# A change to a kernel

A Trainium2 kernel in Tile. Each change is traced through the code before it is run; then its result is given, and at the end why.

## The inputs

From the reference program:

~~~python
D_MODEL = 1024
BATCH = 1
SEQ = 256
DEPTH = 2
GRID_W = 64
CTX_LEN = 256
NORM_EPS = 1e-6
N_MOD = 6
D_RNN = 1024
LRU_HEADS = 16
LRU_BW = D_RNN // LRU_HEADS
LRU_C = 8.0
CONV_W = 4
CONV_LEFT = 2
RET_HEADS = 8
RET_DK = 64
RET_DV = 128
RET_CHUNK = 128
ATT_HEADS = 16
ATT_KV_HEADS = 4
ATT_HD = 64
ATT_WIN = 128
ATT_BLOCK = 128
ROPE_BASE = 10000.0
N_GROUPS = 4
EXPERTS_PER_GROUP = 8
N_EXPERTS = N_GROUPS * EXPERTS_PER_GROUP
TOP_K = 2
D_EXPERT = 512
MOE_BLOCK = 128
N_BRANCHES = 3
IN_SPLITS = (D_RNN, D_RNN, RET_HEADS * RET_DK, RET_HEADS * RET_DK, RET_HEADS * RET_DV,
             RET_HEADS * RET_DV, ATT_HEADS * ATT_HD, ATT_KV_HEADS * ATT_HD, ATT_KV_HEADS * ATT_HD,
             N_BRANCHES * D_MODEL)
D_IN = sum(IN_SPLITS)
CTX_STATE_PARTS = (0, 3, 4, 7, 8)
kernel_name = 'hybrid_lru_retention_swa_hmoe_dit'
~~~

The reference program's inputs, by name, type and shape:

~~~text
x: float32 [1, 256, 1024]
c: float32 [1, 1024]
ctx: float32 [1, 256, 1024]
c_ctx: float32 [1024]
w_mod: float32 [2, 1024, 6144]
b_mod: float32 [2, 6144]
norm1_g: float32 [2, 1024]
norm2_g: float32 [2, 1024]
w_in: float32 [2, 1024, 9728]
lru_conv_w: float32 [2, 4, 1024]
lru_conv_b: float32 [2, 1024]
lru_wa: float32 [2, 2, 16, 64, 64]
lru_ba: float32 [2, 2, 1024]
lru_wx: float32 [2, 2, 16, 64, 64]
lru_bx: float32 [2, 2, 1024]
lru_lambda: float32 [2, 2, 1024]
ret_lambda: float32 [2, 2, 8]
attn_sink: float32 [2, 16]
w_branch_a: float32 [2, 1024, 1024]
w_branch_b: float32 [2, 1024, 1024]
w_branch_c: float32 [2, 1024, 1024]
w_out: float32 [2, 1024, 1024]
router_group_w: float32 [2, 1024, 4]
router_group_b: float32 [2, 4]
router_expert_w: float32 [2, 1024, 32]
router_expert_b: float32 [2, 32]
expert_w_gate: float32 [2, 32, 1024, 512]
expert_w_up: float32 [2, 32, 1024, 512]
expert_w_down: float32 [2, 32, 512, 1024]
final_norm_g: float32 [1024]
~~~

## The kernel

This version passes the check below. Parts that the changes do not touch are left out, as marked.

~~~python
import collections
import math
from contextlib import ExitStack
import numpy as np
import concourse.bass as bass
import concourse.tile as tile
from concourse import mybir
from concourse._compat import with_exitstack
F32 = mybir.dt.float32
F32R = mybir.dt.float32r
I32 = mybir.dt.int32
AF = mybir.ActivationFunctionType
ALU = mybir.AluOpType
AX = mybir.AxisListType
P = 128
D = 1024
KT = D // P
SEG = 256
# ... lines 19 to 23 left out
NE = 32
DE = 512
CAP = 64
# ... lines 27 to 30 left out
def _const_table():
    f32 = np.float32
    cols, at = [], {}
    def put(name, a):
        a = np.asarray(a, f32).reshape(P, -1)
        at[name] = (sum(c.shape[1] for c in cols), a.shape[1])
# ... lines 37 to 43 left out
    base = np.where((dd < 32)[:, None], row[None, :], col[None, :]).astype(f32)
# ... lines 45 to 66 left out
    put("io", np.broadcast_to(np.arange(1, CAP + 1)[None, :], (P, CAP)))
    put("ip", (p % CAP + 1)[:, None])
    return np.ascontiguousarray(np.concatenate(cols, axis=1)), at
@with_exitstack
def body(ctx: ExitStack, tc: tile.TileContext, A, cst, at, out):
    nc = tc.nc
    sb = ctx.enter_context(tc.tile_pool(name="sb", bufs=1))
    psp = ctx.enter_context(tc.tile_pool(name="psp", bufs=8, space=bass.MemoryType.PSUM))
    BUFS = {"uT": 4, "yhl": 4, "y32": 2, "mg": 2, "raw": 2, "ws": 6, "dc": 1, "t4": 7, "t2": 11, "da": 1}
    SIZE = {"uT": 2048, "yhl": 2048, "y32": 2048, "mg": 2048, "raw": 2048, "ws": 1024, "dc": 2048, "t4": 1024,
            "t2": 512, "da": 640}
    cnt = [0]
    def T(tag, shape, dt=F32, name=None):
        cnt[0] += 1
        n = int(np.prod(shape[1:]))
        if tag in BUFS:
            assert n <= SIZE[tag], (tag, shape)
            return sb.tile(list(shape), dt, tag=tag, bufs=BUFS[tag], name=f"{name or tag}_{cnt[0]}",
                           padded_shape=[P, *shape[1:]] if shape[0] != P else None)
        return sb.tile(list(shape), dt, tag=tag, name=f"{name or tag}_{cnt[0]}")
    def S(shape, dt=F32, name="sm", bufs=2):
        cnt[0] += 1
        return sb.tile(list(shape), dt, tag=name, bufs=bufs, name=f"{name}_{cnt[0]}")
    def PS(shape, name="ps"):
        cnt[0] += 1
        return psp.tile(list(shape), F32, tag="ps", bufs=8, name=f"{name}_{cnt[0]}")
# ... lines 93 to 123 left out
    hd = tc.dram_tile([SEG, D], F32, name="h_dram")
    hx = tc.dram_tile([2 * SEG, D], F32, name="h_mid_dram")
    def src_rows(L, t):
        if L == 0:
            return A["ctx"][0, t * P:(t + 1) * P] if t < 2 else A["x"][0, (t - 2) * P:(t - 1) * P]
        return hd[(t - 2) * P:(t - 1) * P]
    class Dense:
        def __init__(self, seq):
            self.seq, self.at, self.raws, self.parts, self.held = seq, 0, {}, {}, 0
        def halves(self, i, kh):
            self.load(i)
            raw = self.raws[i][:, 4 * kh:4 * kh + 4]
            hi = T("ws", [P, 4, 256], F32R, name="whi")
            lo = T("ws", [P, 4, 256], F32R, name="wlo")
# ... lines 138 to 144 left out
        def load(self, upto):
            for i in range(len(self.raws), min(upto + 1, len(self.seq))):
                w2d, c0 = self.seq[i]
                self.raws[i] = T("raw", [P, 8, 256])
                nc.sync.dma_start(self.raws[i], w2d[:, c0:c0 + 256].rearrange("(k p) n -> p k n", p=P))
# ... lines 150 to 153 left out
        def ahead(self):
            self.load(self.at + 1)
            self.split(self.at)
        def step(self):
# ... lines 158 to 160 left out
            self.load(i + 2)
            self.split(i + 1)
            return self.parts[i]
        def T(self, x, n0, n1):
            xhi, xlo = x
            his, los = self.step()
            ps = [PS([P, n1 - n0], "pT") for _ in range(2)]
            for kh in range(2):
                for j in range(2):
                    for k in range(4):
                        kk = 4 * kh + k
                        wh, wl = his[kh][:, k, j * P:(j + 1) * P], los[kh][:, k, j * P:(j + 1) * P]
                        pe.matmul(ps[j], wh, xhi(kk)[:, n0:n1], start=kk == 0, stop=False)
                        pe.matmul(ps[j], wh, xlo(kk)[:, n0:n1], start=False, stop=False)
                        pe.matmul(ps[j], wl, xhi(kk)[:, n0:n1], start=False, stop=kk == 7)
                    tick()
            return ps
        def first(self, x):
            xhi, xlo = x
            self.load(1)
            ps = [[PS([P, 512], "pT") for _ in range(2)] for _ in range(2)]
            for kh in range(2):
# ... lines 183 to 185 left out
                for c in range(2):
                    hi = T("ws", [P, 4, 256], F32R, name="whi")
                    lo = T("ws", [P, 4, 256], F32R, name="wlo")
# ... lines 189 to 191 left out
                if kh:
                    self.at = 2
                    self.parts = {0: None, 1: None}
                    self.load(3)
# ... lines 196 to 208 left out
        def N(self, x, t0, t1):
# ... lines 210 to 212 left out
            for b in range(t0 // 2, t1 // 2):
# ... lines 214 to 225 left out
    def dense_list(L):
        w, seq = A["w_in"][L], []
# ... lines 228 to 232 left out
        def br(x, nm):
            return [s for dc in range(4) for s in ((w, C_GATE + D * x + 256 * dc), (A[nm][L], 256 * dc))]
# ... lines 235 to 239 left out
        return seq + [(A["w_out"][L], 256 * n) for n in range(4)]
# ... lines 241 to 244 left out
    nc.sync.dma_start(craw[:, 0], A["c"].rearrange("b (p k) -> p (b k)", k=8))
    nc.sync.dma_start(craw[:, 1], A["c_ctx"].rearrange("(p k) -> p k", k=8))
# ... lines 247 to 250 left out
    hs = {}
    for t in range(4):
        hs[t] = T("t4", [P, D], name="h0")
        nc.sync.dma_start(hs[t], src_rows(0, t))
    def load_mod0(i, half, kq, tag):
        w = T(tag, [P, 4, 512], name="wmod")
        nc.sync.dma_start(w, A["w_mod"][0, :, i * D + 512 * half:i * D + 512 * half + 512]
                          .rearrange("(p k) n -> p k n", k=8)[:, 4 * kq:4 * kq + 4])
        return w
    def load_mod(L, i, kq, tag):
        w = T(tag, [P, 2, D], name="wmod")
        nc.sync.dma_start(w, A["w_mod"][L, :, i * D:(i + 1) * D]
                          .rearrange("(p k) n -> p k n", k=8)[:, 2 * kq:2 * kq + 2])
        return w
    def load_bias(L, i):
        bt = T("t2", [P, SEG], name="bmod")
        pool.memset(bt, 0.0)
        for m in range(2):
            src = A["b_mod"][L, i * D:(i + 1) * D]
# ... lines 270 to 276 left out
    rows, lam_all = [T("t2", [96, P], name="rows") for _ in range(DEPTH)], T("t2", [P, 64], name="lam")
    sinkb = sb.tile([P, 32], F32, tag="sinkb", name="sinkb")
    def load_small(n):
        if n == 2:
            for dst, nm in ((lam_all[:, 32:64], "ret_lambda"), (sinkb, "attn_sink")):
                nc.sync.dma_start(dst, bass.AP(tensor=A[nm].tensor, offset=A[nm].offset, ap=[[0, P], [1, 32]]))
            return
        L = 0 if n < 2 else 1
        for o, nr, nm in (((0, 8, "norm1_g"), (8, 32, "lru_conv_w"), (40, 8, "lru_conv_b")) if n == 0 else
# ... lines 286 to 288 left out
            src = A[nm][L] if len(A[nm].shape) == 2 else A[nm][L].rearrange("j d -> (j d)")
            nc.sync.dma_start(rows[L][o:o + nr, :], src.rearrange("(r c) -> r c", c=P))
    for n, tag in enumerate(["yhl"] * 4 + ["y32"] * 2 + ["mg"] * 2):
        half, i, kq = n // 4, 1 - n // 2 % 2, n % 2
        wmod[i, half, kq] = load_mod0(i, half, kq, tag)
# ... lines 294 to 297 left out
        if n in (3, 5):
            dns[0].load(n // 2 - 1)
    vec = []
    def vectors(L):
        ps = PS([P, 96])
# ... lines 303 to 340 left out
    mod_d = [[tc.dram_tile([2, D], F32, name=f"modd{L}_{i}") for i in range(6)] for L in range(DEPTH)]
    modT = [[None] * 6 for _ in range(DEPTH)]
    def mod_vec(L, i):
        ps = PS([P, SEG], "psmod")
        bt = None
        for kh in range(2):
            ws = [load_mod(L, i, 2 * kh + n, "mg") for n in range(2)]
# ... lines 348 to 350 left out
            for k in range(4):
                for g in range(4):
                    tc.keep_in_program_order(
                        pe.matmul(ps[32 * g:32 * g + 32], sT[:, 4 * kh + k], ws[k // 2][:, k % 2, g * SEG:(g + 1) * SEG],
# ... lines 355 to 371 left out
    def mod_half(half):
        pss = [PS([P, P], "psmod") for _ in range(2)]
        for i in (1, 0):
            for kq in range(2):
                w = wmod.pop((i, half, kq))
                for k in range(4):
                    for g in range(4):
                        pe.matmul(pss[i][32 * g:32 * g + 32], sT[:, 4 * kq + k], w[:, k, g * P:(g + 1) * P],
                                  start=kq + k == 0, stop=kq == 1 and k == 3, tile_position=(0, 32 * g))
# ... lines 381 to 389 left out
    def bcast(dst, dram_row):
        nc.sync.dma_start(dst, bass.AP(tensor=dram_row.tensor, offset=dram_row.offset, ap=[[0, P], [1, D]]))
    soon, pend, fills, ticks, rate = collections.deque(), collections.deque(), [iter(())], [0], [1.0]
    def tick():
# ... lines 394 to 396 left out
        for _ in range(int(ticks[0] * rate[0]) - int((ticks[0] - 1) * rate[0])):
# ... lines 398 to 406 left out
    def staged(units, step):
# ... lines 408 to 411 left out
        return [[f for _, _, f in sorted(rows[n], key=lambda r: r[:2])] for n in range(min(rows), max(rows) + 1)]
# ... lines 413 to 418 left out
    def rope_T(ps, scale, n0, kind, name, then=None, dst=None):
        x = T("t2", [P, 512], name=name) if dst is None else dst
        act.activation(x[:, n0:], ps, AF.Copy, scale=scale)
        def rest():
            pr = PS([P, SEG], "prot")
            pe.matmul(pr, C("rot" + kind), x[:, SEG:], start=True, stop=True)
            tmp = T("t2", [P, SEG], name="rtmp")
            dve.tensor_mul(tmp, pr, C("sin" + kind))
            dve.tensor_mul(x[:, SEG:], x[:, SEG:], C("cos" + kind))
            dve.tensor_add(x[:, SEG:], x[:, SEG:], tmp)
# ... lines 429 to 432 left out
    def rms_scale(x, junk):
# ... lines 434 to 436 left out
        rsqrt(rs, ss, 1.0 / D, 1)
        return rs
    def norm1(L, hs):
        xs = {}
        xt = [T("uT", [P, 2, D], name="xn") for _ in range(2)]
        rs = {}
        xs = {t: xt[t // 2][:, t % 2] for t in range(4)}
        if L:
            s4, r4 = S([P, 4, 2], name="n1s", bufs=1), S([P, 4, 1], name="n1r", bufs=1)
            for n in range(2):
                cc = slice(512 * n, 512 * n + 512)
                for t in range(4):
                    act.activation(xs[t][:, cc], hs[t][:, cc], AF.Square, accum_out=s4[:, t, n:n + 1])
            for b in range(2):
                sl = slice(2 * b, 2 * b + 2)
                dve.tensor_reduce(r4[:, sl], s4[:, sl], axis=AX.X, op=ALU.add)
                rsqrt(r4[:, sl], r4[:, sl], 1.0 / D, 2)
            for t in range(4):
                tc.keep_in_program_order(dve.tensor_scalar(xs[t], hs[t], r4[:, t], None, op0=ALU.mult))
        for t in range(0 if L else 5):
            if t < 4:
                rs[t] = rms_scale(hs[t], xs[t])
            if t:
                if t % 2:
                    act.activation(xs[t - 1], hs[t - 1], AF.Copy, scale=rs[t - 1])
                else:
                    dve.tensor_scalar(xs[t - 1], hs[t - 1], rs[t - 1], None, op0=ALU.mult)
        hi, lo = [], []
        for _ in range(2):
            hi.append(T("uT", [P, 4, 512], F32R, name="uhi"))
            lo.append(T("uT", [P, 4, 512], F32R, name="ulo"))
        us, early = {}, modT[L][0] is None
        pss = [PS([P, 4, P], "psu") for _ in range(8)]
# ... lines 470 to 506 left out
    def load_lru_w(L, c):
# ... lines 508 to 512 left out
        for di in range(2):
            for ty, nm in enumerate(("lru_wa", "lru_wx")):
                for par in range(2):
                    nc.sync.dma_start(
                        wb[64 * par:64 * par + 64, :, 2 * di + ty, 64 * par:64 * par + 64],
                        A[nm][L, di, 4 * c + par:4 * c + 4:2].rearrange("k i j -> i k j"))
    def lru(L, dn, u, q0, between):
        vt = vec[L]
        y = [T("y32", [P, 4, 512], name="ya") for _ in range(2)]
# ... lines 522 to 525 left out
    def lru_block(L, dn, x, q0, vt, y, c):
        px, py = dn.first(x) if dn.at == 0 and q0 == 0 else (dn.T(x, 0, 512), None)
# ... lines 528 to 563 left out
        py = py or dn.T(x, q0, 512)
# ... lines 565 to 577 left out
        def scan(kk):
            Tt, Q, G = st["T"], st["Q"], st["G"]
            k, hs = 2 * c + kk, []
            for di in range(2):
# ... lines 582 to 592 left out
                hs.append(h)
            dve.tensor_add(hs[0][:, q0:], hs[0][:, q0:], hs[1][:, q0:])
            dve.scalar_tensor_tensor(y[k // 4][:, k % 4, q0:], hs[0][:, q0:], 0.25, ges[kk], op0=ALU.mult, op1=ALU.mult)
# ... lines 596 to 601 left out
    def retention(L, dn, x, q0):
        t0 = q0 // P
        s0 = q0 // SEG
        nt = 4 - t0
        z, mf, mb = C("z"), C("mf"), C("mb")
        st, H = {}, [{} for _ in range(8)]
# ... lines 608 to 641 left out
        def value(h, ts):
# ... lines 643 to 645 left out
            for t in ts:
                ops = [(d["sA"][:, jt, (t - t0) * P:(t - t0 + 1) * P], jt) for jt in range(2)]
# ... lines 648 to 651 left out
        def norm(h):
# ... lines 653 to 656 left out
            for t in range(t0, 4):
                dve.bn_stats(st6[:, t], py[:, t])
                dve.bn_aggr(mv[:, t], st6[:, t])
            rsqrt(rs[:, t0:], mv[:, t0:, 1:2], 1.0, nt)
            sgh = d["sg"][:, :, hh * P:(hh + 1) * P]
            yc = T("t2", [P, 4, P], name="ryc")
            dve.tensor_sub(yc[:, t0:], py[:, t0:], mv[:, t0:, 0:1].to_broadcast([P, nt, P]))
            dve.tensor_mul(sgh, sgh, rs[:, t0:].to_broadcast([P, nt, P]))
            dve.tensor_mul(sgh, sgh, yc[:, t0:])
        def put(h):
            d, hh = H[h], h % 2
            if "y" not in st:
                st["y"] = [T("y32", [P, 4, 512], name="yb") for _ in range(2)]
            pt = PS([P, 4, P], "pryT")
            for t in range(t0, 4):
                pe.transpose(pt[:, t], d["sg"][:, t - t0, hh * P:(hh + 1) * P], ident)
            act.activation(st["y"][h // 4][:, h % 4, q0:], pt[:, t0:].rearrange("p t n -> p (t n)"), AF.Copy, scale=0.5)
# ... lines 674 to 679 left out
        def keys(c):
            pk = dn.T(x, 0, 512)
            kt = T("t4", [P, 2, 512], name="rk2") if L else [T("t2", [P, 512], name="rk") for _ in range(2)]
# ... lines 683 to 692 left out
        def gates(pr):
            sg = T("t2", [P, 2, 256], name="rg") if L else T("t4", [P, 4, 256], name="rg")
            for b, ps in enumerate(dn.N(x, t0, 4)):
# ... lines 696 to 714 left out
    def attention(L, dn, x, q0):
        t0 = q0 // P
        pk = dn.T(x, 0, 512)
        ks, ys, Q = [], {}, [None] * 4
        def stack(kr, i):
# ... lines 720 to 722 left out
            else:
                kk = [T("t4", [P, 2, 512], F32R, name="ak2") for _ in range(2)]
# ... lines 725 to 734 left out
        for b, ps in enumerate(dn.N(x, 0, 4)):
# ... lines 736 to 783 left out
        def put(G, g, s):
            if "y" not in ys:
                ys["y"] = [T("y32", [P, 4, 512], name="yc") for _ in range(2)]
# ... lines 787 to 800 left out
        for g in range(4):
            for s in range(q0 // SEG, 2):
                G = {}
                for hg in range(4):
                    ds = [{} for _ in range(1 if s == 0 else 2)]
                    def val(G=G, ds=ds, g=g, hg=hg, s=s):
                        value(G, [[ds[0]["pT"][:, 2 * i + kt] for kt in range(2)] for i in range(2)] if s == 0
                              else [[d["pT"][:, kt] for kt in range(4)] for d in ds], g, hg)
                    for i, d in enumerate(ds):
                        more = []
                        if i == len(ds) - 1:
# ... lines 812 to 862 left out
    def out_proj(L, dn, mm, q0, ex):
        t0 = q0 // P
        m2 = T("mg", [P, 2, D], name="mod2")
        for m in range(2 if L == 0 else 1):
            bcast(m2[:, m], mod_d[L][2][m])
        a2 = T("mg", [P, 2, D], name="a2")
        g2 = T("t4", [P, D], name="g2")
        bcast(g2, A["norm2_g"][L])
# ... lines 871 to 873 left out
        hs, vs, ss = {}, {}, S([P, 4, 4], name="vss", bufs=1)
        for t in range(t0, 4):
            hs[t] = T("t4", [P, D], name="h")
            nc.sync.dma_start(hs[t], src_rows(L, t))
        if L == 0:
            v01 = T("uT", [P, 2, D], name="v01")
            vs = {t: v01[:, t] for t in range(2)}
        vs.update((t, T("t4", [P, D], name="v")) for t in (2, 3))
        for nch in range(4):
            ps = dn.N(mm, t0, 4)
            if nch < 2:
                ex.load((7 if nch else 3) if L else (5 if nch else 1))
            for b in range(t0 // 2, 2):
                for i in range(2):
                    t = 2 * b + i
                    tmp = T("t2", [P, 256], name="otmp")
                    cc = slice(256 * nch, 256 * nch + 256)
                    dve.scalar_tensor_tensor(tmp, ps[b - t0 // 2][:, i], 0.5, m2[:, 1 - b, cc], op0=ALU.mult, op1=ALU.mult)
                    dve.tensor_add(hs[t][:, cc], hs[t][:, cc], tmp)
                    q = slice(32 * nch, 32 * nch + 32)
                    dve.tensor_mul(by_block(vs[t])[:, q], hs[t][:, cc].rearrange("p (q k) -> p q k", k=8),
                                   a2[:, 1 - b, cc].rearrange("p (q k) -> p q k", k=8))
                    act.activation(tmp, hs[t][:, cc], AF.Square, accum_out=ss[:, t, nch:nch + 1])
        return hs, vs, ss
    def onehot(R, qd, NTL):
        OH = T("ws", [P, NTL, 4, CAP], F32R, name="OH")
        dve.tensor_tensor(OH, C("io")[:, None, None, :].to_broadcast([P, NTL, 4, CAP]),
                          R[:, :, 4 * qd:4 * qd + 4].unsqueeze(3).to_broadcast([P, NTL, 4, CAP]), op=ALU.is_equal)
        return OH
    def norm2_router(L, vs, ss, q0, ex):
        t0 = q0 // P
        NTL = 4 - t0
        s2, s2n = T("raw", [P, 2, D], name="s2"), T("raw", [P, 2, D], name="s2n")
# ... lines 907 to 909 left out
        da = T("da", [P, 288 + NTL * NE], name="rt")
# ... lines 911 to 913 left out
        nc.sync.dma_start(wr[:, :, 0:4], A["router_group_w"][L].rearrange("(p k) n -> p k n", p=P))
        nc.sync.dma_start(wr[:, :, 4:36], A["router_expert_w"][L].rearrange("(p k) n -> p k n", p=P))
        br = S([P, 36], name="br", bufs=1)
        for o, n, nm in ((0, 4, "router_group_b"), (4, 32, "router_expert_b")):
            s = A[nm][L]
            nc.sync.dma_start(br[:, o:o + n], bass.AP(tensor=s.tensor, offset=s.offset, ap=[[0, P], [1, n]]))
        ex.load(10 if L else 8)
        vh = [T("uT", [P, 2, D], F32R, name="vhi") for _ in range(NTL // 2)]
        vl = [T("uT", [P, 2, D], F32R, name="vlo") for _ in range(NTL // 2)]
        lg = T("t2", [P, NTL, 36], name="lg")
        def part(tl, eng):
            hi, lo, v = vh[tl // 2][:, tl % 2], vl[tl // 2][:, tl % 2], vs[t0 + tl]
# ... lines 926 to 928 left out
        for b in range(t0 // 2, 2):
            sl = slice(2 * b, 2 * b + 2)
            dve.tensor_reduce(rs[:, sl], ss[:, sl], axis=AX.X, op=ALU.add)
            rsqrt(rs[:, sl], rs[:, sl], 1.0 / D, 2)
# ... lines 933 to 935 left out
        for b in range(NTL // 2):
            vT = {}
            for tl in (2 * b, 2 * b + 1):
                for kh in range(2):
                    ps = PS([P, 4, P], "pvT")
                    for k in range(4):
                        kk = 4 * kh + k
                        pe.transpose(ps[:, k], vs[t0 + tl][:, kk * P:(kk + 1) * P], ident)
                    vT[tl, kh] = T("t2", [P, 4, P], name="vT")
                    (dve.tensor_copy if kh and t0 + tl > 1 else act.copy)(vT[tl, kh], ps)
            for tl in (2 * b, 2 * b + 1):
                for k in range(8):
                    pe.matmul(pl[:, tl], vT[tl, k // 4][:, k % 4], wr[:, k], start=k == 0, stop=k == 7)
        for tl in range(NTL - 2):
            part(tl, dve)
# ... lines 951 to 995 left out
        for tl in range(NTL):
            pe.transpose(pt[:, tl], R[:, tl], ident)
# ... lines 998 to 1023 left out
        dve.tensor_scalar(nb, ct, float(CAP), None, op0=ALU.is_gt)
        for m in range(2, NTL * P // CAP):
            dve.tensor_scalar(tm, ct, float(CAP * m), None, op0=ALU.is_gt)
# ... lines 1027 to 1031 left out
        dve.tensor_scalar(bs, bs, float(CAP), float(-CAP), op0=ALU.mult, op1=ALU.add)
        ov = t3(NE, "ov", 1)
        dve.tensor_scalar(ov, R, float(CAP), None, op0=ALU.is_gt)
# ... lines 1035 to 1044 left out
        ni = S([1, 1], I32, name="ni", bufs=1)
        dve.tensor_copy(ni, en[0:1, NE - 1:NE])
        return dict(OH=OH, vh=vh, vl=vl, R=R, RT=RT, W2=W2, V12=V12, w12=w12, en=en, ni=ni, NTL=NTL, t0=t0)
    class Experts:
        def __init__(self, L, slots):
            self.L, self.slots, self.tiles = L, slots, []
# ... lines 1051 to 1058 left out
            self.tags, ring = [], collections.deque(slots)
# ... lines 1060 to 1064 left out
        def load(self, n):
            for i in range(len(self.tiles), min(n, len(self.seq))):
                e, kind, kh = self.seq[i]
                src = A["expert_w_" + kind][self.L, e].rearrange("(p k) n -> p k n", p=P)
                tag, ks = self.tags[i], []
                nt = 2 if tag in ("ws", "t4") else 1
                per = src.shape[1] // 2 // nt
                for t in range(nt):
                    w = T(tag, [P, per, src.shape[2]], name="we")
                    k0 = per * (nt * kh + t)
                    nc.sync.dma_start(w, src[:, k0:k0 + per])
                    ks += [w[:, k] for k in range(per)]
                self.tiles.append(ks)
        def get(self, e0, kind):
            i = self.seq.index((e0, kind, 0))
            self.load(i + 4)
            return [self.tiles[i + g] + self.tiles[i + 2 + g] for g in range(2)]
    def swiglu(pg, pu, wsl, n):
        th = T("t2", [P, DE], name="mth")
        act.activation(th[:n], pg[:n], AF.Tanh, scale=0.5)
        dve.scalar_tensor_tensor(th[:n], th[:n], 1.0, pg[:n], op0=ALU.add, op1=ALU.mult)
        hh = T("t2", [P, DE], name="mh")
# ... lines 1087 to 1089 left out
    def moe(L, r, ex, hs):
        NTL, t0 = r["NTL"], r["t0"]
        vh, vl, R, RT, W2 = r["vh"], r["vl"], r["R"], r["RT"], r["W2"]
        acc, NP = [], NE // 2
        keep = tc.keep_in_program_order
        def mm(*a, **k):
            keep(pe.matmul(*a, **k))
        if L:
            m5 = [T("t4", [P, D], name="mod5") for _ in range(NTL // 2)]
            for m in range(NTL // 2):
                bcast(m5[m], mod_d[L][5][m])
        else:
            for t in range(4):
                nc.sync.dma_start(hx[t * P:(t + 1) * P], hs[t])
        ex.load(len(ex.slots))
        OHs, xTs, sels, sl, hTs, ys = {}, {}, {}, {}, {}, {}
        def select(p):
            sels[p] = T("t2", [NE, 2, CAP], F32R, name="sel")
            dve.tensor_copy(sels[p], ident[:NE, 2 * p:2 * p + 2].unsqueeze(2).to_broadcast([NE, 2, CAP]))
        def gather(qd, kh):
            if kh == 0:
                OHs[qd] = r["OH"] if qd == 0 else onehot(R, qd, NTL)
                xTs[qd] = []
            OHf = OHs[qd].rearrange("p t e s -> p t (e s)")
            xT = T("ws", [P, 4, 256], name="xT")
            xTs[qd].append(xT)
            for kp in (2 * kh, 2 * kh + 1):
                ps = PS([P, 2, 256], "pxT")
                for i in range(2):
                    k = 2 * kp + i
                    n = 0
                    for tl in range(NTL):
                        for vv in (vh, vl):
                            mm(ps[:, i], vv[tl // 2][:, tl % 2, k * P:(k + 1) * P], OHf[:, tl],
                                      start=n == 0, stop=n == 2 * NTL - 1)
                            n += 1
                (act.copy if kp % 2 else dve.tensor_copy)(xT[:, 2 * (kp % 2):2 * (kp % 2) + 2], ps)
        def slots(p):
            e0, pi, OHf = 2 * p, p % 2, OHs[p // 2].rearrange("p t e s -> p t (e s)")
            pw = PS([P, 2, 2], "pwsl")
            for tl in range(NTL):
                mm(pw.rearrange("p e i -> p (e i)"), OHf[:, tl, pi * P:(pi + 1) * P],
                          W2[:, tl, e0:e0 + 2].rearrange("p e i -> p (e i)"), start=tl == 0, stop=tl == NTL - 1)
            wsl = S([P, 1], name="wsl", bufs=2)
            for g in range(2):
                dve.tensor_reduce(wsl[64 * g:64 * g + 64], pw[64 * g:64 * g + 64, g], axis=AX.X, op=ALU.add)
            prb = PS([P, NTL * P], "prb")
            mm(prb, sels.pop(p).rearrange("e g s -> e (g s)"), RT.rearrange("e t n -> e (t n)"),
                      start=True, stop=True)
            OHT = T("t2", [P, NTL * P], F32R, name="OHT")
            dve.tensor_scalar(OHT, prb, C("ip"), None, op0=ALU.is_equal)
            sl[p] = wsl, OHT
        def into(p):
            xT, pgu = xTs[p // 2], []
            for kind in ("gate", "up"):
                wts = ex.get(2 * p, kind)
                ps = PS([P, DE], "p" + kind)
                for k in range(8):
                    if p == 0 and kind == "gate" and k == 4:
                        gather(0, 1)
                    for g in range(2):
                        o = p % 2 * P + 64 * g
                        mm(ps[64 * g:64 * g + 64], xT[k // 4][:, k % 4, o:o + 64],
                                  wts[g][k], start=k == 0, stop=k == 7, tile_position=(0, 64 * g))
                pgu.append(ps)
            if p == 0:
                slots(0)
            hTs[p] = swiglu(*pgu, sl[p][0], P)
        def flip(p):
            pt = PS([P, 4, P], "phT")
            for f in range(4):
                keep(pe.transpose(pt[:, f], hTs[p][:, f * P:(f + 1) * P], ident))
            hTs[p] = T("t2", [P, 4, P], name="hT")
            act.copy(hTs[p], pt)
        def down(p):
            wts, hT = ex.get(2 * p, "down"), hTs.pop(p)
            yh, yl = T("t4", [P, D], F32R, name="myh"), T("t4", [P, D], F32R, name="myl")
            ys[p] = yh, yl
            for half in range(2):
                cc = slice(512 * half, 512 * half + 512)
                pd = PS([P, 512], "pdn")
                for f in range(4):
                    for g in range(2):
                        mm(pd[64 * g:64 * g + 64], hT[:, f, 64 * g:64 * g + 64], wts[g][f][:, cc],
                                  start=f == 0, stop=f == 3, tile_position=(0, 64 * g))
                rows_out(yh[:, cc], yl[:, cc], pd, cc, P)
        def rows_out(yh, yl, pd, cc, n):
            y = pd
            if L:
                y = T("t2", [n, 512], name="my")
                dve.tensor_mul(y, pd, m5[0][:n, cc])
            act.copy(yh, y)
            dve.tensor_sub(yl, y, yh.bitcast(F32))
        def combine(p):
            (yh, yl), OHT = ys.pop(p), sl.pop(p)[1]
            last = p >= NP - 2 and not L
            if p == NP - 2 and not L:
                for tl in range(NTL):
                    a, h = acc[tl // 2][:, tl % 2], hs[t0 + tl]
                    dve.tensor_mul(a, a, m5[1 if t0 + tl < 2 else 0])
                    dve.tensor_add(h, h, a)
            if not acc and not L:
                acc.extend(T("mg", [P, 2, D], name="acc") for _ in range(NTL // 2))
            for half in range(2):
                cc = slice(512 * half, 512 * half + 512)
                for tl in range(NTL):
                    ps = PS([P, 512], "pcb")
                    mm(ps, OHT[:, tl * P:(tl + 1) * P], yh[:, cc], start=True, stop=False)
                    mm(ps, OHT[:, tl * P:(tl + 1) * P], yl[:, cc], start=False, stop=True)
                    if L:
                        h = hs[t0 + tl][:, cc]
                        dve.tensor_add(h, h, ps)
                        continue
                    dst = acc[tl // 2][:, tl % 2, cc]
                    if last:
                        h = hs[t0 + tl][:, cc]
                        dve.tensor_mul(dst, ps, m5[1 if t0 + tl < 2 else 0][:, cc])
                        (pool if tl < NTL // 2 else dve).tensor_add(h, h, dst)
                    elif p == 0:
                        dve.tensor_copy(dst, ps)
                    else:
# ... lines 1211 to 1217 stand in the diff
                bcast(fg, A["final_norm_g"])
            if p == NP - 2 and L == 0:
                m5 = [T("ws", [P, D], name="mod5") for _ in range(NTL // 2)]
                for m in range(NTL // 2):
                    bcast(m5[m], mod_d[L][5][m])
                for t in range(4):
                    hs[t] = T("t4", [P, D], name="h")
# ... lines 1225 to 1254 stand in the diff
        nblk = nc.values_load(r["ni"][0:1, 0:1], min_val=0, max_val=NTL * P * 2 // CAP)
        with tc.For_i(0, nblk, 1):
            ef = S([P, NE], name="ef", bufs=1)
            dve.tensor_scalar(ef, r["en"], float(CAP), base, op0=ALU.mult, op1=ALU.is_le)
            e1 = S([P, 1], name="e1f", bufs=1)
            dve.tensor_reduce(e1, ef, axis=AX.X, op=ALU.add)
            ei = S([1, 1], I32, name="ei", bufs=1)
            dve.tensor_scalar(ei, e1[0:1], float(NE - 1), None, op0=ALU.min)
            ev = nc.sync.value_load(ei[0:1, 0:1], min_val=0, max_val=NE - 1)
            vb = S([P, NTL, 2], name="vb", bufs=1)
            dve.tensor_scalar(vb, V12, base, None, op0=ALU.subtract)
            oh = [T("t2", [P, NTL, CAP], name="xoh") for _ in range(2)]
            for i in range(2):
                dve.tensor_tensor(oh[i], C("io")[:, None, :].to_broadcast([P, NTL, CAP]),
                                  vb[:, :, i:i + 1].to_broadcast([P, NTL, CAP]), op=ALU.is_equal)
            pw = PS([CAP, 2], "xpw")
            for i in range(2):
                for tl in range(NTL):
                    pe.matmul(pw[:, 0:1], oh[i][:, tl], w12[:, tl, i:i + 1], start=i + tl == 0,
                              stop=i == 1 and tl == NTL - 1)
            wsl = S([CAP, 1], name="xwsl", bufs=1)
            dve.tensor_scalar(wsl, pw[:, 0:1], 0.5, None, op0=ALU.mult)
            dve.tensor_add(oh[0], oh[0], oh[1])
            ohr = T("t2", [P, NTL, CAP], F32R, name="xohr")
            dve.tensor_copy(ohr, oh[0])
            pt = PS([CAP, NTL, P], "xpt")
            for tl in range(NTL):
                pe.transpose(pt[:, tl], oh[0][:, tl], ident)
            OHT = T("t2", [CAP, NTL, P], F32R, name="xOHT")
            dve.tensor_copy(OHT, pt)
            xT = T("t2", [P, 8, CAP], name="xxT")
            px = PS([P, 8, CAP], "xpx")
            for k in range(8):
                n = 0
                for tl in range(NTL):
                    for vv in (vh, vl):
                        pe.matmul(px[:, k], vv[tl // 2][:, tl % 2, k * P:(k + 1) * P], ohr[:, tl],
                                  start=n == 0, stop=n == 2 * NTL - 1)
                        n += 1
            dve.tensor_copy(xT, px)
            pgu = {}
            for kind in ("gate", "up"):
                ps = PS([CAP, DE], "xp" + kind)
                for kq in range(4):
                    w = T("ws", [P, 2, DE], name="xw")
                    nc.sync.dma_start(w, A["expert_w_" + kind][L, bass.ds(ev, 1)]
                                      .rearrange("a (p k) n -> p (a k) n", p=P)[:, 2 * kq:2 * kq + 2])
                    for k in range(2):
                        pe.matmul(ps, xT[:, 2 * kq + k], w[:, k], start=kq + k == 0, stop=kq == 3 and k == 1)
                pgu[kind] = ps
            hh = swiglu(pgu["gate"], pgu["up"], wsl, CAP)
            pt = PS([P, 4, CAP], "xphT")
            for f in range(4):
# ... lines 1308 to 1323 stand in the diff
                    cc = slice(512 * half, 512 * half + 512)
                    ps = PS([P, 512], "xpc")
                    pe.matmul(ps, OHT[:, tl], yh[:, cc], start=True, stop=False)
                    pe.matmul(ps, OHT[:, tl], yl[:, cc], start=False, stop=True)
                    dst = dsts[tl][:, cc]
                    dve.tensor_add(dst, dst, ps)
            dve.tensor_scalar(base, base, float(CAP), None, op0=ALU.add)
    def mod_steps():
        for L, i in [(0, 2), (0, 4), (0, 3), (0, 5)] + [(1, i) for i in range(6)]:
            yield from mod_vec(L, i)
    fills[0] = mod_steps()
    for L in range(DEPTH):
        q0 = 0 if L == 0 else SEG
        dn = dns[L]
        if L == 0:
            load_lru_w(0, 0)
        u = norm1(L, hs)
        if not L:
            load_mask()
        load_tables()
        early, late = retention(L, dn, u, q0)
        ya = lru(L, dn, u, q0, early)
        ya, steps = split_y(ya, q0)
        push(steps[:3])
        yb = late(steps[3:])
        for _ in fills[0]:
            pass
        mg = [T("mg", [P, 4, 512], name="mg") for _ in range(2)]
        for dc in range(4):
            product(0, dc, dn, ya, gate(dn, u, q0), q0, mg)
        drain()
        yb, steps = split_y(yb["y"], q0)
        push(steps)
        yc, query = attention(L, dn, u, q0)
        rate[0] = 1.15 if L == 0 else 0.9
        query(0)
        query(1)
        for dc in range(4):
            product(1, dc, dn, yb, gate(dn, u, q0), q0, mg)
            if dc < 2:
                query(dc + 2)
        rate[0] = 1.0
        drain()
        yc, steps = split_y(yc["y"], q0)
        push(steps)
        mm, steps = split_y(mg, q0, ("y32", "uT"))
        for dc in range(4):
            ths = gate(dn, u, q0)
            drain()
            product(2, dc, dn, yc, ths, q0, mg)
            if dc:
                push(steps[:2] if dc == 1 else steps[dc:dc + 1])
        drain()
        if L == 0:
            ex = Experts(L, ["dc"] + ["yhl"] * 4 + ["y32"] * 2 + ["ws*", "raw", "mg*", "mg*", "raw", "t4+", "t4+"])
        else:
            ex = Experts(L, ["uT"] * 2 + ["dc"] + ["yhl"] * 4 + ["y32"] * 2 + ["ws*"] + ["raw"] * 2 + ["mg", "mg", "t4+"])
        hs, vs, ss = out_proj(L, dn, mm, q0, ex)
        r = norm2_router(L, vs, ss, q0, ex)
        fg = moe(L, r, ex, hs)
        if L == 0:
            for t in (2, 3):
                nc.sync.dma_start(src_rows(1, t), hs[t])
            dns[1].load(1)
    halves, fs = [slice(512 * n, 512 * n + 512) for n in range(2)], S([P, 2, 2], name="fss", bufs=1)
    for n, cc in enumerate(halves):
        for t in (2, 3):
            junk = T("t2", [P, 512], name="junk")
            act.activation(junk, hs[t][:, cc], AF.Square, accum_out=fs[:, t - 2, n:n + 1])
    for t in (2, 3):
        rs, rt = S([P, 1], name="ss", bufs=4), S([P, 1], name="rs", bufs=4)
        dve.tensor_reduce(rs, fs[:, t - 2], axis=AX.X, op=ALU.add)
        rsqrt(rt, rs, 1.0 / D, 1)
        for cc in halves:
            dve.scalar_tensor_tensor(hs[t][:, cc], hs[t][:, cc], rt, fg[:, cc], op0=ALU.mult, op1=ALU.mult)
            nc.sync.dma_start(out[0, (t - 2) * P:(t - 1) * P, cc], hs[t][:, cc])
_INS = ['x', 'c', 'ctx', 'c_ctx', 'w_mod', 'b_mod', 'norm1_g', 'norm2_g', 'w_in', 'lru_conv_w', 'lru_conv_b',
        'lru_wa', 'lru_ba', 'lru_wx', 'lru_bx', 'lru_lambda', 'ret_lambda', 'attn_sink', 'w_branch_a',
        'w_branch_b', 'w_branch_c', 'w_out', 'router_group_w', 'router_group_b', 'router_expert_w',
        'router_expert_b', 'expert_w_gate', 'expert_w_up', 'expert_w_down', 'final_norm_g']
def kernel(**inputs):
# ... lines 1405 to 1415 left out
    table, at = _const_table()
    arrays["in_const_dram"] = table
    cst = nc.dram_tensor("in_const_dram", table.shape, _mybir.dt.from_np(table.dtype), kind="ExternalInput").ap()
    out = nc.dram_tensor("out_0_dram", (1, SEG, D), F32, kind="ExternalOutput").ap()
# ... lines 1420 to 1423 left out
~~~

## The check

Each version is built for the chip and then run in the instruction-level simulator with its race detector on. The run must end, and the outputs must be finite and agree with the reference within bounds. A version can fail by a data race, a semaphore race, a deadlock, NaN or inf, wrong values, a read of memory that it has not written, or a refusal by the build. The simulator fills memory that was never written with NaN and refuses most reads of bytes that still belong to an earlier tile. Tile gives a tile its slot at its first write; tiles of one tag take their slots in the order in which the code first writes them, while other ready work may be reordered; a deadlock over slots is found when the kernel is built. The race detector takes semaphore waits and drains, with what follows from them, as order. Queue order serves between TensorE's matmuls and transposes, except in the row-tile case below; on another engine it does not order a compute instruction's write after an earlier compute instruction's read, whatever the distance. It also counts as data races, when nothing orders them, two engines on one PSUM bank and 32-partition quadrant, reads included; two matmuls from different row tiles of one tiling mode into one bank and quadrant; and two Pool instructions in which different Q7 cores both read or both write the same 16 partitions, the cores being counted from each operand's start partition. A wait on an engine's compute instruction covers its earlier compute instructions. Most reads of SBUF or PSUM bytes last written under another tensor's name are refused, padding included.

## Change 1, to the kernel above

~~~diff
--- before.py
+++ after.py
@@ -1211,7 +1211,7 @@
                         dve.tensor_add(dst, dst, ps)
         gather(0, 0)
         select(0)
-        fg = None
+        fg = nblk = None
         for p in range(NP):
             if p == NP - 1 and L:
                 fg = T("t4", [P, D], name="fg")
@@ -1225,30 +1225,28 @@
                     nc.sync.dma_start(hs[t], hx[t * P:(t + 1) * P])
             if p == NP // 2:
                 down(p - 1)
+                ex.load(12 * p + sum(t[-1] != "*" for t in ex.slots))
                 combine(p - 1)
-                ex.load(12 * p + 4)
-                moe_rest(L, r, [hs[t0 + tl] if L else acc[tl // 2][:, tl % 2] for tl in range(NTL)], rows_out)
-                gather(p // 2, 0)
                 gather(p // 2, 1)
-                select(p)
-                slots(p)
-            if p + 1 < NP and p + 1 != NP // 2:
+                moe_rest(L, r, nblk, [hs[t0 + tl] if L else acc[tl // 2][:, tl % 2] for tl in range(NTL)], rows_out)
+            if p + 1 < NP:
                 select(p + 1)
             into(p)
             if p % (NP // 2):
                 down(p - 1)
             flip(p)
-            if p + 1 < NP and p + 1 != NP // 2:
+            if p + 1 < NP:
                 if p % 2:
                     gather((p + 1) // 2, 0)
-                    gather((p + 1) // 2, 1)
+                    if p + 1 != NP // 2:
+                        gather((p + 1) // 2, 1)
                 slots(p + 1)
             if p % (NP // 2):
                 combine(p - 1)
         down(NP - 1)
         combine(NP - 1)
         return fg
-    def moe_rest(L, r, dsts, rows_out):
+    def moe_rest(L, r, nblk, dsts, rows_out):
         NTL, vh, vl, V12, w12 = r["NTL"], r["vh"], r["vl"], r["V12"], r["w12"]
         base = S([P, 1], name="base", bufs=1)
         dve.memset(base, 0.0)
@@ -1308,16 +1306,16 @@
                 pe.transpose(pt[:, f], hh[:CAP, f * P:(f + 1) * P], ident[:CAP, :CAP])
             hT = T("t2", [P, 4, CAP], name="xhT")
             act.copy(hT, pt)
-            wd = [T("ws", [P, D], name="xwd") for _ in range(4)]
-            for f in range(4):
-                nc.sync.dma_start(wd[f], A["expert_w_down"][L, bass.ds(ev, 1)]
-                                  .rearrange("a (p k) n -> p (a k) n", p=P)[:, f])
             yh, yl = T("t4", [CAP, D], F32R, name="xyh"), T("t4", [CAP, D], F32R, name="xyl")
             for half in range(2):
                 cc = slice(512 * half, 512 * half + 512)
                 ps = PS([CAP, 512], "xpd")
-                for f in range(4):
-                    pe.matmul(ps, hT[:, f], wd[f][:, cc], start=f == 0, stop=f == 3)
+                for fh in range(2):
+                    wd = T("ws", [P, 2, 512], name="xwd")
+                    nc.sync.dma_start(wd, A["expert_w_down"][L, bass.ds(ev, 1)]
+                                      .rearrange("a (p k) n -> p (a k) n", p=P)[:, 2 * fh:2 * fh + 2, cc])
+                    for f in (2 * fh, 2 * fh + 1):
+                        pe.matmul(ps, hT[:, f], wd[:, f % 2], start=f == 0, stop=f == 3)
                 rows_out(yh[:, cc], yl[:, cc], ps, cc, CAP)
             for tl in range(NTL):
                 for half in range(2):
~~~

### Trace

**Step 1. The hunks.**
- Hunk 1: `fg = nblk = None` adds a local name in `moe`.
- Hunk 2a, at p == NP // 2 = 8: `ex.load(12 * p + sum(...))` replaces `ex.load(12 * p + 4)` and moves above `combine(p - 1)`. It touches the ring tags dc, yhl, y32, raw, t4, and in layer 1 also uT and mg.
- Hunk 2b: `gather(4, 0)`, `select(8)` and `slots(8)` move into trip p = 7, and `gather(4, 1)` moves ahead of `moe_rest`. Tags ws (OH, two xT), t2 (sel, OHT), wsl and ps are touched.
- Hunk 2c: `moe_rest` gains the argument `nblk`.
- Hunk 3: four `[P, D]` tiles `xwd` become four `[P, 2, 512]` tiles, written inside the half loop, tag ws.

**Step 2. The name nblk.** Does None reach `tc.For_i(0, nblk, 1)`? The line `nblk = nc.values_load(r["ni"][0:1, 0:1], ...)` lies outside the diff, after `base` is set, and still runs in `moe_rest`. It overwrites the argument before the loop. The call passes `L, r, nblk, [...], rows_out` against `def moe_rest(L, r, nblk, dsts, rows_out)`, so the positions agree. The argument is dead weight.

**Step 3. Order of the pair loop by hand, NP = 16.**
- p = 0: `select(1)`, `into(0)`, with `gather(0, 1)` and `slots(0)` inside it, then `flip(0)` and `slots(1)`. Unchanged.
- p = 7: `select(8)` gives `sels[8]`. Then `into(7)`, `down(6)`, `flip(7)`. Since p % 2 is 1, `gather(4, 0)` makes `OHs[4]` and `xTs[4] = [xT0]`. The inner test `p + 1 != NP // 2` is false, so the second half waits. `slots(8)` reads `OHs[4]`, pops `sels[8]` and sets `sl[8]`. Then `combine(6)`.
- p = 8: `down(7)` pops `hTs[7]`, written by `flip(7)`. Then the load, `combine(7)`, `gather(4, 1)`, which appends xT1, `moe_rest`, `select(9)` and `into(8)`.
- `into(8)` indexes `xT[k // 4]` with 0 and 1, both present, and `sl[8][0]`, present. No second `slots(8)` remains. 8 % 8 = 0 skips the lower `down` and `combine`.
- p = 15: `p + 1 < NP` is false, as before.

Every dictionary entry is made once before its use, and nothing is popped twice.

**Step 4. Does anything moved earlier read data that moe_rest changes?** `onehot(R, 4, NTL)` reads R, and `slots(8)` reads W2 and RT. The printed body of `moe_rest` writes base, its own small tiles and `dsts` (acc or hs). R, W2, RT, vh and vl are not among them, so the values match those of the later position.

**Step 5. ws slots, six.** At the end of p = 7 the live ones are OH4 and xT4a, and then xT4b; OH3, xT3a and xT3b have no reader left. Across the loop OH4 (needed by `slots(9)`), xT4a and xT4b stay, leaving three. The "ws*" load used its slots in the first filling; lines 1060 to 1064, which consume the star, are left out, but the new count treats a starred slot as used once.

Inside the loop, eight `xw` tiles are each read by two matmuls and released, so three slots rotate. The old four `wd` tiles were all needed for both halves and would not have fitted in three. The new form writes wd for (half 0, fh 0), reads it with f = 0, 1, then the next; each tile is finished before a fourth is needed. No cycle forms: a matmul waits only for its own tile and earlier work. This closes at `wd = T("ws", [P, 2, 512], ...)` inside `for fh`.

**Step 6. The new wd access.** The source is `[1, 512, 1024]` rearranged with p = 128 to `[128, 4, 1024]`; the slice `[:, 2 * fh:2 * fh + 2, cc]` is `[128, 2, 512]`, equal to the tile. The tile has 1024 elements, within `SIZE["ws"]`. For f = 3: fh = 1, index 1, k = 3, the same weight row group as `[:, f]` before. `cc` holds columns 512·half onward, and the matmul reads `wd[:, f % 2]`, `[128, 512]` F32, beside hT in F32. `start=f == 0` and `stop=f == 3` span both fh trips of one `xpd` tile, so the sum is complete; 512 fp32 columns are one bank, as the Trainium skill's PSUM page requires. There is no row tiling here.

**Step 7. The early ex.load.** Each pair has 12 tiles, so pair 8 starts at 96. Layer 0 has 14 slots, three starred: the load reaches 107, tiles 96 to 106. With a ring of 11 these replace tiles 85 to 95, of pairs 6 and 7, whose last reader is `down(7)`, the line above. Layer 1 has 15 slots, one starred: tiles 96 to 109 replace 82 to 95; 82 and 83 belong to pair 7, consumed by `into(7)`. So no tile of the load waits for something behind the loop through its ring predecessor. The meaning of "+" is in the left-out lines and is not guessed at; it is counted as a ring slot here.

**Step 8. t4 slots, seven, since the load now stands before combine(7).**
- Layer 0: hs went to `hx` and its tiles have no later reader before the reload at p = 14. Two "t4+" entries are four tiles; yh7 and yl7 make six.
- Layer 1: hs 2, m5 1, one "t4+" entry 2, yh7 and yl7 2: exactly seven.

In the loop `xyh` and `xyl` replace yh7 and yl7 after `combine(7)`, which stands before the loop; six and seven again. It fits in both layers, with nothing to spare in layer 1. The fg tile at p = 15 is not affected by this load, which stops at 110.

**Step 9. t2 and wsl.** Only OHT8 newly crosses the loop; sel8 is consumed in `slots(8)`. The loop needs at once about oh[0], oh[1], ohr, OHT and xT, and later OHT, th, hh, hT and my. With OHT8 that is six or so of eleven, plus router tiles whose tags are left out. A normal odd trip already holds sel, th, hh, hT and three OHT tiles, so the loop is no tighter. `wsl` has bufs=2: wsl7 is read by `into(7)` and wsl8 by `into(8)`; the loop uses `xwsl`.

**Step 10. Ordering over the loop.** OH4, xT4, OHT8 and the prefetched weights are ordinary tiles written before and read after, so Tile's tracked dependencies and semaphores order them. `gather(4, 1)` writes PSUM by TensorE and is copied out by ScalarE and VectorE under the same tracking; its `pxT` slots are released at those copies. The `keep` chain runs from `combine(7)` to `gather(4, 1)` and on to `into(8)`, in code order, so by itself it closes no cycle. More DMAs may be in flight at loop entry than the former four tiles, but each still has its own tile and tracked wait.

**Step 11. Weighing.** No fault was followed to a failure. The riskiest new access is `into(8)` reading xT4 and prefetched weights after a loop that rotates ws and t4; three free ws slots suffice because of `for fh in range(2)`, and t4 closes at seven in layer 1. What remains is a slot deadlock through the unseen ring lines. The forecast is that the version passes.

Verdict before the run: it passes the check (chance of passing: 88 in 100).

### Result

The version deadlocked.

~~~text
DeadlockException: Deadlock detected!
Tile base_3483_18383 (needed by I-18384, InstMemset from kernel.py::1252) is waiting for a slot of tag 'base' of pool 'sb' (bufs=1); all of that tag's slots are held by base_1724_9514.
Tile dca_2099_11242 (needed by I-11243, InstDMACopy from kernel.py::102) is waiting for a slot of tag 'da' of pool 'sb' (bufs=1); all of that tag's slots are held by rt_1313_7710.
Tile xw_1739_9652 (needed by I-9530, BassTileLoopBlock from kernel.py::1254) is waiting for a slot of tag 'ws' of pool 'sb' (bufs=6); only 3 of that tag's slots are held (by OH_1676_9304, xT_1677_9306, xT_1721_9477), but this control-flow block can't start until as many are free as its body uses.
Tile we_1780_9816 (needed by I-9817, InstDMACopy from kernel.py::1075) is waiting for a slot of tag 'y32' of pool 'sb' (bufs=2); all of that tag's slots are held by we_1700_9419, we_1701_9421.
Tile we_1783_9837 (needed by I-9838, InstDMACopy from kernel.py::1075) is waiting for a slot of tag 'raw' of pool 'sb' (bufs=2); all of that tag's slots are held by we_1702_9423, we_1703_9425.
Tile we_1792_9871 (needed by I-9872, InstDMACopy from kernel.py::1075) is waiting for a slot of tag 'dc' of pool 'sb' (bufs=1); all of that tag's slots are held by we_1708_9435.
Tile we_1793_9873 (needed by I-9874, InstDMACopy from kernel.py::1075) is waiting for a slot of tag 'yhl' of pool 'sb' (bufs=4); all of that tag's slots are held by we_1709_9437, we_1710_9439, we_1711_9441, we_1712_9443.
If the tiles on a line above must be live at the same time, raise bufs= for their tag or give some of them another tag.
  line 1418, in kernel: with _tile.TileContext(nc) as tc:
~~~

## Trying a fix

The `ws` line names the cause: `OH_1676`, `xT_1677` and `xT_1721` hold three of six slots, and the loop cannot start. They are `OHs[4]` and its two xT tiles; `slots(9)` and `into(8)` read them only after the loop, so moving both gathers ahead of `moe_rest` closed the cycle. The body creates eight `xw` and four `xwd` tiles; rotation does not make that a three-slot body. The other lines wait behind it: `base_1724` waits for release, and `we_1780` needs later pairs. The body must create at most three `ws` tiles. Reusing three keeps the gathers early. In `t2`, layer 1 creates ten body tiles, and OHT8 now also crosses; letting `hT` reuse the spent `xT` restores the former total of ten.

~~~diff
--- before.py
+++ after.py
@@ -1292,8 +1292,9 @@
             dve.tensor_copy(xT, px)
             pgu = {}
+            xw = [T("ws", [P, 2, DE], name="xw") for _ in range(3)]
             for kind in ("gate", "up"):
                 ps = PS([CAP, DE], "xp" + kind)
                 for kq in range(4):
-                    w = T("ws", [P, 2, DE], name="xw")
+                    w = xw[(kq + (kind == "up")) % 3]
                     nc.sync.dma_start(w, A["expert_w_" + kind][L, bass.ds(ev, 1)]
                                       .rearrange("a (p k) n -> p (a k) n", p=P)[:, 2 * kq:2 * kq + 2])
@@ -1305,5 +1306,5 @@
             for f in range(4):
                 pe.transpose(pt[:, f], hh[:CAP, f * P:(f + 1) * P], ident[:CAP, :CAP])
-            hT = T("t2", [P, 4, CAP], name="xhT")
+            hT = xT[:, 0:4]
             act.copy(hT, pt)
             yh, yl = T("t4", [CAP, D], F32R, name="xyh"), T("t4", [CAP, D], F32R, name="xyl")
@@ -1312,5 +1313,5 @@
                 ps = PS([CAP, 512], "xpd")
                 for fh in range(2):
-                    wd = T("ws", [P, 2, 512], name="xwd")
+                    wd = xw[(2 * half + fh + 2) % 3]
                     nc.sync.dma_start(wd, A["expert_w_down"][L, bass.ds(ev, 1)]
                                       .rearrange("a (p k) n -> p (a k) n", p=P)[:, 2 * fh:2 * fh + 2, cc])
~~~

Three held tiles plus three body tiles make six `ws` slots in both layers. Each reload waits for the matmuls on that tile, and the indices continue in rotation from gate through up to down. `hT` is written after the gate and up matmuls have read `xT`. The chief risk is layer 1, which this message did not reach: `t4` closes at exactly seven, and left-out tiles could still matter. `t2` needs no more than before the change, so passing is likely. Chance of passing: 86 in 100.

The patched version passed the check.

The run confirms that the build gets past both loops and the simulator passes; the patched version was not run on a chip. The patch cures the fault for the check and keeps the early gathers. The twelve weight loads of the loop body now share three tiles. The runs show that creating three is enough; that the body "must create at most three" is more than they show, since how the build counts a body's use is not printed. Whether `hT = xT[:, 0:4]` was needed was not tested alone.

## Why change 1 failed

The deciding rule is in the message: a control-flow block "can't start until as many are free as its body uses". The passing kernel's body also creates eight `xw` tiles and four of the other weight tiles, and starts with six `ws` slots, so the demand is not the plain number of requests. The exact count is not printed. Before the change both gathers came after `moe_rest`, and the previous quad's `ws` tiles had no reader left.

On a chip. The build stops while the instructions are being ordered, so no program exists and nothing reaches a chip.

The trace in hindsight. Step 5 went wrong: "three slots rotate", closed at the `wd` line inside `for fh`, and with it "No cycle forms". It took it as enough that the body's tiles take and return slots one by one, as straight-line code does, and left out that the block can't start until as many are free as its body uses. Its remark that the old four `wd` "would not have fitted in three" looked at liveness only.

Step 9 repeats the error for `t2`. It counts "six or so" live at once, OHT8 included, while the printed body creates eight tiles in layer 0 and ten in layer 1, beside that held tile. Its conclusion that the loop is no tighter than an odd trip did not follow, although the message does not blame `t2` for the loop.

Step 10's "closes no cycle" holds for the `keep` chain by itself, of which it speaks, but the step did not look at the loop as one unit. Step 11's "three free ws slots suffice" inherits step 5. The patched version makes three suffice by creating three `ws` tiles in the body and writing each of them four times.

To carry over. When a change keeps tiles live across a `tc.For_i` block, compare each shared tag's free slots at entry with what the whole body uses, not with how many of its tiles are live at one moment.
